# A change to a kernel

A Trainium2 kernel in raw Bass. Each change is traced through the code before it is run; then its result is given, and at the end why.

## The inputs

From the reference program:

~~~python
D_MODEL = 1024
BATCH = 1
SEQ = 256
DEPTH = 1
DEC_BATCH = 8
DEC_SEQ = 1
PAST_LEN = 256
PAGE_SIZE = 128
N_HEADS = 16
N_KV_HEADS = 8
HEAD_DIM = 64
ATT_WIDTH = N_HEADS * HEAD_DIM
KV_WIDTH = N_KV_HEADS * HEAD_DIM
Q_BLOCK = 128
FORGET_BIAS_INIT = 3.0
SSM_EXPAND = 2
D_INNER = SSM_EXPAND * D_MODEL
SSM_HEAD_DIM = 64
SSM_HEADS = D_INNER // SSM_HEAD_DIM
SSM_GROUPS = 4
D_STATE = 128
CONV_WIDTH = 4
CONV_DIM = D_INNER + 2 * SSM_GROUPS * D_STATE
SSD_CHUNK = 128
N_EXPERTS = 16
N_EXPERT_GROUPS = 4
EXPERTS_PER_GROUP = N_EXPERTS // N_EXPERT_GROUPS
TOP_K = 2
D_FF_EXPERT = D_MODEL // 2
IN_SIZES = (ATT_WIDTH, KV_WIDTH, KV_WIDTH, N_HEADS, D_INNER, CONV_DIM, SSM_HEADS, D_MODEL, D_MODEL)
IN_DIM = ATT_WIDTH + 2 * KV_WIDTH + N_HEADS + D_INNER + CONV_DIM + SSM_HEADS + 2 * D_MODEL
EPS = 1e-6
kernel_name = 'fox_ssd_gated_moe_adaln_decode_step'
~~~

The reference program's inputs, by name, type and shape:

~~~text
x_prompt: float32 [1, 256, 1024]
x_sample: float32 [8, 1, 1024]
cache_k: float32 [1, 20, 128, 8, 64]
cache_v: float32 [1, 20, 128, 8, 64]
cache_logf: float32 [1, 20, 128, 16]
state_ssm: float32 [1, 8, 32, 64, 128]
state_conv: float32 [1, 8, 3, 3072]
page_table: int32 [8, 2]
c_prompt: float32 [1, 1024]
c_sample: float32 [8, 1024]
w_mod: float32 [1, 1024, 6144]
b_mod: float32 [1, 6144]
g_norm1: float32 [1, 1024]
g_norm2: float32 [1, 1024]
w_in: float32 [1, 1024, 9264]
b_f: float32 [1, 16]
g_q: float32 [1, 64]
g_k: float32 [1, 64]
conv_w: float32 [1, 4, 3072]
conv_b: float32 [1, 3072]
dt_bias: float32 [1, 32]
a_log: float32 [1, 32]
d_skip: float32 [1, 32]
g_ssm: float32 [1, 2048]
w_pa: float32 [1, 1024, 1024]
w_pb: float32 [1, 2048, 1024]
w_o: float32 [1, 1024, 1024]
w_router: float32 [1024, 16]
b_router: float32 [16]
w_gate: float32 [1, 16, 1024, 512]
w_up: float32 [1, 16, 1024, 512]
w_down: float32 [1, 16, 512, 1024]
~~~

## The kernel

This version passes the check below. Parts that the changes do not touch are left out, as marked.

~~~python
import concourse.bass as bass
from concourse import mybir
from contextlib import ExitStack
F32 = mybir.dt.float32
BF16 = mybir.dt.bfloat16
I32 = mybir.dt.int32
ALU = mybir.AluOpType
ACT = mybir.ActivationFunctionType
AX = mybir.AxisListType
D = 1024
NP, NS = 256, 8
T = NP + NS
NC = NS + 1
KD = D // 128
NH, NKV, HD = 16, 8, 64
PAGE, NPG = 128, 2
KVW = NKV * HD
DI, SH, SG, NST = 2048, 32, 4, 128
CD = DI + 2 * SG * NST
NCB = CD // 128
NXB = DI // 128
HB = SH + NH
NE, EPG, NG, FF = 16, 4, 4, 512
EPS = 1e-6
COL_K, COL_V, COL_F = D, D + KVW, D + 2 * KVW
COL_Z = COL_F + NH
COL_X = COL_Z + DI
COL_DT = COL_X + CD
COL_G = COL_DT + SH
IN_DIM = COL_G + 2 * D
TOK = [(0, 128), (128, 128), (256, NS)]
TURN = (0, 2, 4, 6, 1, 3, 5, 7)
SW = 256
SLOT = KD * SW
NSLOT = 6
WW = 512
NBANK = 7
BLK = 64
XW = 3 + NP + 4 * NS
XO = XW - 3
def build(nc, t):
    ctx = ExitStack()
    with ctx:
        def sb(name, shape, dt=F32):
            return ctx.enter_context(nc.sbuf_tensor(name, shape, dt))
        def sem(name):
            return ctx.enter_context(nc.semaphore(name))
        ring = sb("weight_ring", [128, NSLOT * SLOT])
        xT = sb("x_residual", [128, KD, T])
# ... lines 50 to 82 left out
        modT = uf[:, cuts[4]:cuts[5]].rearrange("p (k n) -> p k n", k=6 * KD)
# ... lines 84 to 114 left out
        ARENA = 14848
        ar = sb("arena", [128, ARENA])
        at = [0]
        def part(n):
            o = at[0]
            at[0] += n
            assert at[0] <= ARENA, at[0]
            return ar[:, o:o + n]
# ... lines 123 to 128 left out
        pb = pbT[:, 0:768].rearrange("p (s k) -> p s k", s=2)
# ... lines 130 to 143 left out
        def ktb(i):
            return ktb_lo[:, i % 5] if i % 5 < 2 else ktb_hi[:, i % 5 - 2]
# ... lines 146 to 160 left out
        dskf = sm2[:, 32:32 + SH]
# ... lines 162 to 193 left out
        def rows3(o, n=NE):
            return mr[:, o:o + 3 * n].rearrange("p (a e) -> p a e", a=3)
# ... lines 196 to 205 left out
        rstd = mr[:, 500:503]
        shdiff = mr[:, 504:568].rearrange("p (c b) -> p c b", c=KD)
        shq = mr[:, 568:576]
        sdiag = mr[0:NS, 576:584]
# ... lines 210 to 215 left out
        banks = [ctx.enter_context(nc.psum_tensor(f"bank{i}", [128, 512], F32)) for i in range(8)]
        sbank = banks[7]
        logits = sbank[:, 320:416].rearrange("p (a e) -> p a e", a=3)
        jobs = [("cT",), ("mc", 0), ("mc", 1), ("xt", 0, 0), ("xt", 0, 1), ("mc", 2), ("xt", 1, 0), ("xt", 1, 1), ("mc", 3)]
        jobs += [("xt", 2, 0), ("xt", 2, 1), ("mc", 4), ("mc", 5), ("ssq", 0), ("mc", 6), ("vecs",)]
        jobs += [("mc", 7), ("mt", 0), ("mt", 1), ("fd",)] + [("k", i) for i in range(4)] + [("q", 0), ("ft",), ("q", 1), ("kn", 0)]
        jobs += [("cst", 0), ("cst", 1), ("q", 2)] + [("kb", i) for i in range(4)] + [("q", 3), ("q", 4), ("qn", 0), ("q", 5)]
        jobs += [("qb", i) for i in range(4)] + [("q", 6), ("q", 7), ("v", 0), ("qn", 1), ("v", 1)]
        jobs += [("qb", i) for i in range(4, 8)] + [("v", 2), ("v", 3)]
        jobs += [("kt", a) for a in range(3)] + [("vt", a) for a in range(3)]
        for c in range(8):
            jobs += [("s", c, 0), ("s", c, 1)]
            if c and c % 2 == 0:
                jobs += [("modt", 1 + c // 2)]
            jobs += [("sc", c, 0), ("sc", c, 1), ("xbc", 3 * c), ("sk", c, 0), ("sk", c, 1),
                     ("xbc", 3 * c + 1), ("pt", c, 0), ("pt", c, 1), ("xbc", 3 * c + 2), ("ss", c), ("o2", c)]
            if c == 7:
                jobs += [("sm",), ("mod", 5), ("ct", 0), ("sp",), ("modt", 5)]
            elif c % 2:
                jobs += [("mod", 2 + c // 2)]
        jobs += [("so", 0), ("ct", 1), ("sx", 0)] + [("z", i) for i in range(4)] + [("so", 1)] + [("bt", a) for a in range(2)]
        jobs += [("bs", 0), ("sx", 1), ("bs", 1)]
        fill = {(0, 1): [("z", 4)], (0, 3): [("z", 5)],
                (0, 5): [("z", 6)], (0, 7): [("z", 7)], (1, 0): [("z", 8), ("zs", 0)],
                (1, 1): [("z", 9)], (1, 2): [("z", 10)], (1, 3): [("z", 11), ("zs", 1)], (1, 4): [("z", 12)],
                (1, 5): [("z", 13), ("zs", 2)], (1, 6): [("z", 14)], (1, 7): [("z", 15), ("zs", 3)]}
        for a in range(2):
            jobs += [("xs", a, g) for g in range(4)]
            if a == 1:
                jobs += [("cx",)]
            jobs += [("cb", a)]
            for b in range(0, 8, 2):
                jobs += [("ab", a, b), ("ab", a, b + 1)]
                for q in range(2):
                    jobs += fill.get((a, b + q), [])
                    if b >= 2:
                        jobs += [("y", a, b + q - 2)]
            jobs += [("y", a, 6), ("y", a, 7)]
        jobs += [("fs", i) for i in range(4)]
        merge = [("g", i) for i in range(16)] + [("pa", i) for i in range(8)]
        for g in range(SG):
            merge.insert(1 + 3 * g, ("yp", g))
        ahead_of = [("g", 0), ("g", 2), ("g", 4), ("g", 7), ("g", 10), ("g", 12), ("g", 14), ("pa", 0)]
        for j in merge:
            if j in ahead_of:
                jobs += [("ssm", ahead_of.index(j))]
            jobs += [j] + ([("ys",)] if j == ("pa", 6) else [])
        jobs += [("yn",), ("sw",)]
        jobs += [("pb", 0), ("sb",)] + [("pb", i) for i in range(1, 4)] + [("shr", i) for i in range(2)] + [("pb", i) for i in range(4, 8)]
        for i in range(8):
            jobs += [("o", i)]
            if i and i % 2 == 0:
                jobs += [("lg", i // 2 - 1)]
        jobs += [("lg", 3), ("lgt",)] + [("hx", a, f) for a in range(3) for f in range(2)] + [("rk",)]
        late = [("yt", a, f) for f in range(2) for a in range(2)] + [("yt", 2, f) for f in range(2)]
        NOBANK = {"mc", "ss", "sm", "ssm", "sc", "lg", "lgt", "zs"}
        bank_of, at_bank = {}, [0] * NBANK
        turned = 5
        for n, j in enumerate([j for j in jobs + late if j[0] not in NOBANK]):
            if j == ("bt", 0):
                turned = 8
            b = (n + turned) % NBANK if j not in late else (5, 6, 4, 0, 1, 2)[late.index(j)]
            at_bank[b] += 1
            bank_of[j] = (b, at_bank[b])
        at_moe = [0] * NBANK
        for j in jobs:
            if j in bank_of:
                at_moe[bank_of[j][0]] += 1
        bank_filled = [sem(f"bank_filled{i}") for i in range(NBANK)]
        bank_read = [sem(f"bank_read{i}") for i in range(NBANK)]
        def slots_of(j):
            k = j[0]
            if k == "mc":
                return [("cond", j[1])]
            if k == "mod":
                return [("mod", 4 * j[1] + i) for i in range(4)]
            if k == "g":
                return [("wide", COL_G + WW * (j[1] // 4), h) for h in range(2)]
# ... lines 294 to 311 left out
        slot_at, slot_count, arrived_at, held_by, before = {}, [0] * NSLOT, {}, {}, {}
# ... lines 313 to 336 left out
        def slot(s):
            r = slot_at[s]
            home = ring[:, r * SLOT:(r + 1) * SLOT] if r < NSLOT else \
                (attT[:].rearrange("p c t -> p (c t)")[:, 0:SLOT] if r == NSLOT else
                 u[:, 12:24, :].rearrange("p c t -> p (c t)")[:, 0:SLOT])
            return home.rearrange("p (k n) -> p k n", k={"cond": 1, "mod": 2, "wide": 4, "pa": 4}.get(s[0], KD))
# ... lines 343 to 347 left out
        head_in = sem("head_vectors_landed")
# ... lines 349 to 404 left out
        shdiff_ready = sem("shift_differences_ready")
# ... lines 406 to 448 left out
        dve_step = sem("dve_step")
# ... lines 450 to 459 left out
        def stepper(eng, own):
            n = {}
            def link(ins, s=own):
                n[s.name] = n.get(s.name, 0) + 1
                ins.then_inc(s, 1)
                eng.wait_ge(s, n[s.name])
            return link
        def filled(eng, j):
            b, n = bank_of[j]
            eng.wait_ge(bank_filled[b], n)
            return banks[b]
        def release(eng, ins, j):
            b, n = bank_of[j]
            ins.then_inc(bank_read[b], 1)
            eng.wait_ge(bank_read[b], n)
        def read_out(eng, j):
            b, n = bank_of[j]
            eng.wait_ge(bank_read[b], n)
# ... lines 478 to 495 left out
        NPAIR = NE // 2
# ... lines 497 to 500 left out
        NMS = len(half)
        def rows_of(s, kind, c):
            w = (512, 512, 1024)[kind]
            if s in quarters:
                return quarters[s][c * w // 1024][:, c * w % 1024:c * w % 1024 + w]
            return half[s][:, c * w:c * w + w]
        def landed_per_use(s):
            return 48 if s // 2 * 2 + 1 in quarters else 32
# ... lines 509 to 511 left out
        def load_no(j, kind, e, h):
            return 4 * turns.index((j, kind)) + 2 * h + e
        def moe_uses(s):
            return len(range(s, 12 * NPAIR, NMS))
        def y_rows(a):
            t0, n = TOK[a]
            return t["y_prompt"].rearrange("o q d -> (o q) d")[t0:t0 + n] if a < 2 else t["y_sample"].rearrange("b o d -> (b o) d")
        def comb_bank(c, last=0):
            return banks[((2, 3, 0, 1, 5, 6, 0, 1), (0, 1, 5, 6, 2, 3, 0, 1), (2, 3, 5, 6, 2, 3, 5, 6))[last][c]]
# ... lines 521 to 523 left out
            def load_small():
                sp.dma_start(wfd[:, :, 0:SH], win[:, :, COL_DT:COL_DT + SH]).then_inc(late_in, 16)
                sp.dma_start(wfd[:, :, SH:HB], win[:, :, COL_F:COL_F + NH]).then_inc(late_in, 16)
            def states_stored(i):
                sp.wait_ge(st_out[i], 16 * len(range(i, NS, 3)))
            def load_half(m):
                (j, kind), h, e, s = turns[m // 4], m // 2 % 2, m % 2, m % NMS
                src = (wg, wu, wdn)[kind][2 * j + e][:, 2048 * h:2048 * h + 2048]
                if s in quarters:
                    for q in range(2):
                        sp.dma_start(quarters[s][q], src[:, 1024 * q:1024 * q + 1024]).then_inc(moe_full[s // 2], 16)
                else:
                    sp.dma_start(half[s], src).then_inc(moe_full[s // 2], 16)
            def load_expert(n):
                for h in range(2):
                    load_half(4 * (n // 2) + 2 * h + n % 2)
            def freed(m, r=0):
                (j, kind), h = turns[m // 4], m // 2 % 2
                if h == 0:
                    sp.wait_ge((gate_half, up_half, down_half)[kind], r * NPAIR + (j + 1))
                else:
                    sp.wait_ge((gate_done, up_done, down_done)[kind],
                               (r * NPAIR + (j + 1)) * 2 if kind == 2 else r * NPAIR + (j + 1))
# ... lines 547 to 590 left out
            def filled_by(job):
                bk, use = bank_of[job]
                sp.wait_ge(bank_filled[bk], use)
# ... lines 594 to 685 left out
            def page(i):
                return pool.value_load(pgs[0:1, bass.ds(i, 1)], min_val=0, max_val=ck.shape[0] - 1)
# ... lines 688 to 738 left out
            def load_state(b):
                if b >= 3:
                    pool.wait_ge(st_out[b % 3], 16 * (b // 3))
                pool.dma_start(sst[b % 3], st_d[b]).then_inc(st_full[b % 3], 16)
# ... lines 743 to 769 left out
            def fetch(r, j):
                pool.wait_ge(idx_ready, r * NPAIR + (j + 1))
                pool.wait_ge(xf_filled, (r * NPAIR + j) * 2 + 1)
                pool.sem_inc(rows_may_move, 1)
                pool.indirect_dma_start(xrow, None, h2_d, bass.IndirectOffsetOnAxis(idx[:, j:j + 1], 0),
                                        bounds_check=T - 1, oob_is_err=False).then_inc(xr_full, 16)
# ... lines 776 to 784 left out
        def _(act):
            link = stepper(act, act_step)
            fn = nc.scalar.activation
            act.dma_start(crow[0:NS, :], t["c_sample"]).then_inc(cond_in, 16)
            act.dma_start(crow[NS:NC, :], t["c_prompt"]).then_inc(cond_in, 16)
            xp = t["x_prompt"].rearrange("o q d -> (o q) d")
            act.dma_start(xin[:, 0, :], xp[0:128, :]).then_inc(x_in, 16)
# ... lines 792 to 801 left out
            for h in range(2):
                act.dma_start(gqk[64 * h:64 * h + 64, 0:1], t["g_q"].rearrange("o d -> d o")).then_inc(head_in, 16)
                act.dma_start(gqk[64 * h:64 * h + 64, 1:2], t["g_k"].rearrange("o d -> d o")).then_inc(head_in, 16)
            act.dma_start(hcol[0:SH, 0:1], t["dt_bias"].rearrange("o d -> d o")).then_inc(head_in, 16)
            act.dma_start(hcol[SH:HB, 0:1], t["b_f"].rearrange("o d -> d o")).then_inc(head_in, 16)
            act.dma_start(hcol[0:SH, 1:2], t["a_log"].rearrange("o d -> d o")).then_inc(head_in, 16)
            act.dma_start(hcol[0:SH, 2:3], t["d_skip"].rearrange("o d -> d o")).then_inc(head_in, 16)
            act.dma_start(brow[:], t["b_router"].rearrange("(o d) -> o d", o=1)).then_inc(head_in, 16)
            def conv_silu(i):
                act.wait_ge(conv_ready, i + 1)
                if i == 12:
                    act.wait_ge(o_k, 48)
                link(fn(u[:, i, 0:NP], cacc[:, i % 2, 0:NP], ACT.Silu))
                link(fn(u[:, i, NP:T], cacc[:, i % 2, NP + 3:XO:4], ACT.Silu), u_ready)
# ... lines 816 to 821 left out
            for j in jobs:
# ... lines 823 to 832 left out
                elif k == "mc":
                    if j[1] == KD - 1:
                        act.wait_ge(cond_used, KD)
                        for h in range(2):
                            fn(condrow[:, 256 * h:256 * h + 256], sbank[:, 256 * h:256 * h + 256], ACT.Copy).then_inc(cond_rows, 1)
                elif k == "mt":
                    act.wait_ge(gsc_ready, j[1] + 1)
# ... lines 840 to 846 left out
                elif k == "fd":
                    read_out(act, j)
                    link(fn(fdw[:, 0, :], fd[:], ACT.Abs))
                    act.wait_ge(head_in, 16 * 9)
                    link(fn(hcol[0:SH, 1:2], hcol[0:SH, 1:2], ACT.Exp))
                    link(fn(fdw[:, 0, :], fdw[:, 0, :], ACT.Exp, scale=-1.0), fd_exp)
# ... lines 853 to 884 left out
                elif k == "s":
                    p = j[2]
                    act.wait_ge(s_max, 2 * j[1] + p + 1)
                    for q, (lo, hi) in enumerate(((0, 128), (128, 384))):
                        link(fn(pb[:, p, lo:hi], pb[:, p, lo:hi], ACT.Exp, bias=sm2[:, 4 * p + q:4 * p + q + 1],
                                accum_out=sm2[:, 4 * p + 2 + q:4 * p + 3 + q]), s_exp if q else act_step)
                elif k == "pt":
# ... lines 892 to 899 left out
                    release(act, fn(xa[:, i % 2, 3 + NP + 3:XW:4], ps[:, NP:T], ACT.Copy), j)
                    if i:
                        conv_silu(i - 1)
                elif k == "sk":
                    b, q = j[1], j[2]
                    release(act, fn(ktb(b)[:, :, 128 * q:128 * q + 128],
                                    ps.rearrange("p (m k) -> p m k", m=4), ACT.Copy), j)
                elif k == "sp":
                    for q in range(NPG):
                        link(fn(psT[:, q, 0:128], ps[:, 128 * q:128 * q + 128], ACT.Copy))
                    release(act, fn(pn[0:NS, 0:128], ps[0:NS, 256:384], ACT.Copy), j)
                elif k == "so":
                    if j[1] == 0:
                        act.dma_start(dskf, t["d_skip"].to_broadcast([128, SH])).then_inc(head_in, 16)
                    act.wait_ge(o_k, 48)
                    release(act, fn(otok[:], ps[:], ACT.Copy), j)
                elif k == "ct":
                    to_s = t["conv_sample"].rearrange("o b w (c p) -> (o b w c) p", p=128)
                    to_p = t["conv_prompt"].rearrange("o b w (c p) -> (o b w c) p", p=128)
                    if j[1] == 0:
                        release(act, fn(ctok[0], ps[:], ACT.Copy), j)
                        act.dma_start(to_s[0:512].rearrange("(r p) c -> p r c", p=128),
                                      ctok[0].rearrange("p (r c) -> p r c", c=128)).then_inc(o_tail, 16)
                    else:
                        fn(ctok[1][0:64, 0:128], ps[0:64, 0:128], ACT.Copy)
                        release(act, fn(ctok[1][0:72, 128:256], ps[0:72, 128:256], ACT.Copy), j)
                        act.dma_start(to_s[512:576], ctok[1][0:64, 0:128]).then_inc(o_tail, 16)
                        act.dma_start(to_p, ctok[1][0:72, 128:256]).then_inc(o_tail, 16)
                elif k == "bs":
                    release(act, fn(wdf[0:NS, 512 * j[1]:512 * j[1] + 512], ps[0:NS, :], ACT.Copy), j)
                    if j[1]:
                        rows = wdf[0:NS, 0:2 * SG * NST].rearrange("b (k g n) -> b k g n", k=2, g=SG)
                        for q in range(2):
                            act.dma_start(bc_d.rearrange("g (b k n) -> b k g n", b=NS, k=2)[:, q], rows[:, q]).then_inc(bs_out, 16)
                        act.wait_ge(u_ready, NCB)
                        act.dma_start(sx_d.rearrange("(c p) b -> p c b", p=128), u[:, 0:NXB, NP:T]).then_inc(bs_out, 16)
                        act.wait_ge(fd_sp, 1)
                        act.dma_start(se_d, ex[:]).then_inc(bs_out, 16)
                elif k == "bt":
                    release(act, fn(btok[:, j[1], :], ps[:], ACT.Copy), j)
                elif k == "cx":
                    release(act, fn(cbx, ps.rearrange("p (g k) -> p g k", g=SG), ACT.Copy), j)
                elif k == "ab":
                    a, b = j[1], j[2]
                    if a == 1:
                        filled(act, j)
                        if b >= 3:
                            filled(act, ("y", 1, b - 3))
                        link(fn(ce[:, b % 3, :], banks[bank_of[j][0]][:], ACT.Exp), et_ready)
                    read_out(act, j)
                    link(fn(wd[:, b % 3, :], wd[:, b % 3, :], ACT.Exp), seg_exp)
# ... lines 951 to 997 left out
                elif k == "o":
# ... lines 999 to 1004 left out
                    act.wait_ge(x_new, i + 1)
                    fn(hT[:, i, 0:NP], xT[:, i, 0:NP], ACT.Copy, scale=gsc[:, i, NS:NC]).then_inc(xgp_ready, 1)
                    act.wait_ge(xs_new, i + 1)
                    if i >= 4:
                        act.wait_ge(lg_done, (i - 4) // 2 + 1)
                    fn(sqr[:, i % 4, :], xT[:, i, :], ACT.Square).then_inc(sq2_ready, 1)
                elif k == "hx":
                    a, f, (t0, n) = j[1], j[2], TOK[j[1]]
# ... lines 1013 to 1017 left out
                elif k == "lgt":
                    act.wait_ge(lg_done, 4)
                    fn(lgs, sbank[:, 0:T], ACT.Copy).then_inc(lgs_ready, 1)
                    act.wait_ge(lgt_done, 1)
                    fn(rw[0][:, 0:2], logits[:, 0:2, NE], ACT.Sqrt, bias=epsc[:], scale=1.0 / D)
# ... lines 1023 to 1028 left out
            def gathered(it, h):
                act.wait_ge(xf_filled, it * 2 + (h + 2))
                for q in range(4):
                    c = 4 * h + q
                    ins = fn(xg[:, c, :], banks[5 + h][:, 128 * q:128 * q + 128], ACT.Identity, bias=shq[:, c:c + 1])
                ins.then_inc(xf_read, 1)
            def put_out(r, j):
                it = r * NPAIR + j
                for q in range(2):
                    act.wait_ge(down_done, it * 2 + (q + 1))
                    if j == NPAIR - 1:
                        fn(last_out[:, 512 * q:512 * q + 512], banks[2 + q][:], ACT.Copy).then_inc(out_ready, 1)
                        continue
                    n = r * (2 * NPAIR - 2) + 2 * j
                    fn(out_parts[0][:, 512 * q:512 * q + 512], banks[2 + q][:], ACT.Copy, scale=wsl[:, j:j + 1])\
                        .then_inc(out_ready, 1)
                    act.wait_ge(rest_ready, n + (q + 1))
                    fn(out_parts[1][:, 512 * q:512 * q + 512], gact, ACT.Copy).then_inc(middle_ready, 1)
            def pair(r, j):
# ... lines 1048 to 1050 left out
                if j:
                    act.wait_ge(parts_ready, r * (2 * NPAIR - 2) + 2 * j)
                fn(gact, banks[0][:], ACT.Silu).then_inc(silu_ready, 1)
                if j + 1 < NPAIR:
                    for h in range(2):
                        gathered(it + 1, h)
                act.wait_ge(actT_done, it + 1)
                fn(aT.rearrange("p k s -> p (k s)"), banks[4][:], ACT.Copy).then_inc(actT_ready, 1)
                put_out(r, j)
            def round_of(r):
                for h in range(2):
                    gathered(r * NPAIR, h)
                for j in range(NPAIR):
                    pair(r, j)
            def finish():
                for j in late[0::2]:
                    ps, (a, f), n = filled(act, j), j[1:], TOK[j[1]][1]
                    release(act, fn(yout[0:n, a, 512 * f:512 * f + 512], ps[0:n, :], ACT.Copy), j)
                    act.dma_start(y_rows(a)[:, 512 * f:512 * f + 512], yout[0:n, a, 512 * f:512 * f + 512]).then_inc(o_y, 16)
# ... lines 1070 to 1081 left out
        def _(dve):
# ... lines 1083 to 1086 left out
            def gain(o, gv):
                return v.scalar_tensor_tensor(gsc[:], modT[:, o:o + KD, :], 1.0,
                                              vec[:, gv:gv + KD].unsqueeze(2).to_broadcast([128, KD, NC]),
                                              ALU.add, ALU.mult)
            def modulated(h):
                def both(x):
                    return x.rearrange("p (x y) n -> p x y n", x=2)[:, :, 2 * h:2 * h + 2, :]
# ... lines 1094 to 1105 left out
            def weigh(a, b):
                dve.wait_ge(seg_exp, 8 * a + b + 1)
                w3 = wd[:, b % 3, :].rearrange("p (h k) -> p h k", h=4)
                link(v.tensor_tensor(w3, w3, cbm[:, b // 2:b // 2 + 1, :].to_broadcast([128, 4, 128]), ALU.mult), w_ready)
            def first_max(src, m, best):
                link(v.tensor_reduce(m, src, AX.X, ALU.max))
                link(v.tensor_tensor(eq, src, m.unsqueeze(2).to_broadcast([128, 3, NE]), ALU.is_equal))
                link(v.tensor_tensor(eq, eq, w16[:].unsqueeze(1).to_broadcast([128, 3, NE]), ALU.mult))
                link(v.tensor_reduce(rw[3], eq, AX.X, ALU.max))
                link(v.tensor_tensor(best, eq, rw[3].unsqueeze(2).to_broadcast([128, 3, NE]), ALU.is_equal))
            def select(r, j, to=sel_bf):
                v.tensor_tensor(to.rearrange("p a (e s) -> p a e s", e=2),
                                iota[:].unsqueeze(1).unsqueeze(1).to_broadcast([128, 3, 2, BLK]),
                                rk1[:, :, 2 * j:2 * j + 2].unsqueeze(3).to_broadcast([128, 3, 2, BLK]),
                                ALU.is_equal).then_inc(sel_ready, 1)
            def route():
                first_max(lg, rw[1], o1)
                link(v.tensor_reduce(og, o1.rearrange("p a (g e) -> p a g e", g=NG), AX.X, ALU.max))
                by_group = [x.rearrange("p a (g e) -> p (a g) e", g=NG) for x in (eq, o1)]
                link(v.tensor_tensor(by_group[0], og.rearrange("p a g -> p (a g)").unsqueeze(2).to_broadcast([128, 3 * NG, EPG]),
                                     by_group[1], ALU.is_equal))
                link(v.scalar_tensor_tensor(lm, eq, -1e30, lg, ALU.mult, ALU.add))
                first_max(lm, rw[2], o2)
                link(v.tensor_tensor(asb[:], o1, o2, ALU.add), asg_ready)
                link(v.tensor_tensor(rw[4], rw[2], rw[1], ALU.subtract), d21_ready)
                link(v.tensor_tensor(eq, o1, o2, ALU.add))
            for j in jobs:
# ... lines 1133 to 1182 left out
                elif k == "fd":
                    ps = filled(dve, j)
                    dve.wait_ge(head_in, 16 * 9)
                    w0, w1, w2 = fdw[:, 0, :], fdw[:, 1, :], fdw[:, 2, :]
                    release(dve, v.tensor_scalar(fd[:], ps[0:HB, 0:T], hcol[:, 0:1], None, ALU.add), j)
# ... lines 1188 to 1229 left out
                elif k in ("kn", "qn"):
                    c0 = 8 if k == "kn" else 4 * j[1]
                    if k == "kn":
                        dve.wait_ge(head_in, 16 * 9)
                    for i in range(4):
                        read_out(dve, (k[0], 4 * j[1] + i))
# ... lines 1236 to 1291 left out
                elif k == "sx":
                    if j[1]:
                        dve.wait_ge(head_in, 16 * 10)
                        for q in range(2):
                            r = slice(64 * q, 64 * q + 64)
# ... lines 1297 to 1315 left out
                elif k == "ab":
                    ps, a, b = filled(dve, j), j[1], j[2]
                    if b > 2 and b % 2:
                        filled(dve, ("y", a, b - 3))
                    if a == 0 and b == 0:
                        dve.wait_ge(bs_out, 64)
                    for i in range(4):
                        h = 4 * b + i
                        if i == 0 and a == 1:
                            dve.wait_ge(et_ready, b + 1)
                        ins = v.tensor_scalar(wd[:, b % 3, 128 * i:128 * i + 128], ps[:, 128 * i:128 * i + 128],
                                              tokc[:, 64 + 32 * a + h:65 + 32 * a + h], 0.0, ALU.subtract, ALU.min)
                    release(dve, ins, j)
                    if b:
                        weigh(a, b - 1)
                elif k == "y":
                    a, b = j[1], j[2]
                    if b == 4:
                        weigh(a, 7)
                    if a == 1 and b == 2:
                        dve.wait_ge(x2_in, 16 * 5)
                        link(v.tensor_tensor(xdt, x2, dq[:, 0:NS].unsqueeze(1).to_broadcast([128, NXB, NS]), ALU.mult), xds_ready)
                    ps = filled(dve, j)
                    for q in range(2):
                        hp, tk = 2 * b + q, slice(128 * a, 128 * a + 128)
                        ins = v.scalar_tensor_tensor(yT[:, hp, tk], u[:, hp, tk], dsk[:, hp:hp + 1],
                                                     ps[:, 128 * q:128 * q + 128], ALU.mult, ALU.add)
                    release(dve, ins, j)
                    if a == 1:
                        dve.wait_ge(z_silu, b // 2 + 1)
                        hp = slice(2 * b, 2 * b + 2)
                        link(v.tensor_tensor(yT[:, hp, 0:NP], yT[:, hp, 0:NP], zb[:, hp, :], ALU.mult), zg_done)
# ... lines 1348 to 1387 left out
                elif k == "yp":
# ... lines 1389 to 1394 left out
                    link(ins, y_ready)
                elif k == "yn":
                    read_out(dve, j)
                    link(v.reciprocal(sm2[:, 32:64], sm2[:, 32:64]))
                    link(v.tensor_tensor(yT[:, :, NP:T], yT[:, :, NP:T],
                                         vec[:, 64:64 + NXB].unsqueeze(2).to_broadcast([128, NXB, NS]), ALU.mult))
                    for g in range(SG):
                        y4 = yT[:, 4 * g:4 * g + 4, NP:T]
                        r4 = sm2[:, 32 + NS * g:40 + NS * g].unsqueeze(1).to_broadcast([128, 4, NS])
                        ins = v.tensor_tensor(y4, y4, r4, ALU.mult)
                    link(ins, y_ready)
                elif k == "pa":
                    ps, i = filled(dve, j), j[1]
                    read_out(dve, ("g", i))
                    release(dve, v.tensor_tensor(gT[:, i, :], gT[:, i, :], ps[:, 0:T], ALU.mult), j)
                elif k == "pb":
                    ps, i = filled(dve, j), j[1]
                    read_out(dve, ("g", 8 + i))
                    release(dve, v.tensor_tensor(gT[:, 8 + i, :], gT[:, 8 + i, :], ps[:, 0:T], ALU.mult), j)
                    link(v.tensor_tensor(gT[:, i, :], gT[:, i, :], gT[:, 8 + i, :], ALU.add), m_ready)
                elif k == "o":
                    ps, i = filled(dve, j), j[1]
                    v.scalar_tensor_tensor(xT[:, i, 0:NP], ps[:, 0:NP], modT[:, 16 + i, NS:NC], xT[:, i, 0:NP],
                                           ALU.mult, ALU.add).then_inc(x_new, 1)
                    release(dve, v.tensor_tensor(sm2[:, 16:24], ps[:, NP:T], modT[:, 16 + i, 0:NS], ALU.mult), j)
                    link(v.tensor_tensor(xT[:, i, NP:T], xT[:, i, NP:T], sm2[:, 16:24], ALU.add), xs_new)
                    v.tensor_tensor(hT[:, i, NP:T], xT[:, i, NP:T], gsc[:, i, 0:NS], ALU.mult).then_inc(xgs_ready, 1)
                elif k == "sw":
                    ps = filled(dve, j)
                    release(dve, v.tensor_copy(shw[0:NC, 1, :], ps[0:NC, 0:NE]), j)
                    link(v.tensor_tensor(shdiff, modT[:, 24:32, 0:NS], modT[:, 24:32, NS:NC].to_broadcast([128, KD, NS]),
                                         ALU.subtract), shdiff_ready)
                    link(v.memset(lg, 0.0))
                    link(gain(32, 56), gsc_ready)
                elif k == "sb":
                    ps = filled(dve, j)
                    release(dve, v.tensor_copy(shw[:, 0, :], ps[:, 0:NE]), j)
                elif k == "lgt":
                    dve.wait_ge(sd_ready, 1)
                    link(v.reciprocal(rstd[:, 0:2], rw[0][:, 0:2]), rstd_ready)
                    link(v.reciprocal(rstd[0:NS, 2:3], rw[0][0:NS, 2:3]), rstd_ready)
                    for a, (t0, n) in enumerate(TOK):
                        ins = v.scalar_tensor_tensor(lg[0:n, a, :], logits[0:n, a, 0:NE], rstd[0:n, a:a + 1],
                                                     shw[0:n, a // 2, :], ALU.mult, ALU.add)
                    link(ins)
                    route()
                elif k == "rk":
                    ps = filled(dve, j)
                    link(v.scalar_tensor_tensor(rk1, ps[:, 0:48].rearrange("p (a e) -> p a e", a=3), 1.0, eq,
# ... lines 1444 to 1447 left out
            def tokens_of(r, j):
                dve.wait_ge(b7_filled, r * NPAIR + (j + 2))
                v.tensor_copy(idf[:, j:j + 1], sbank[:, 0:1])
                v.tensor_scalar(past, sbank[:, 0:1], 0.5, 4096.0, ALU.is_lt, ALU.mult).then_inc(past_ready, 1)
                dve.wait_ge(past_ready, r * (2 * NPAIR) + (2 * j + 1))
                v.tensor_tensor(idf[:, j:j + 1], idf[:, j:j + 1], sbank[:, 1:2], ALU.add).then_inc(past_ready, 1)
                dve.wait_ge(past_ready, r * (2 * NPAIR) + (2 * j + 2))
                v.scalar_tensor_tensor(idx[:, j:j + 1], idf[:, j:j + 1], -1.0, past, ALU.add, ALU.add).then_inc(idx_ready, 1)
            def weights_of(r, j):
                for e in range(2):
                    r0, c0 = BLK * e, 2 + 2 * j + e
                    ins = v.tensor_reduce(wsl[r0:r0 + BLK, j:j + 1], sbank[r0:r0 + BLK, c0:c0 + 2 * NE + 1:NE], AX.X, ALU.add)
                ins.then_inc(b7_read, 1)
            def choice_weights():
                dve.wait_ge(rk_exp, 1)
                link(v.tensor_scalar(rw[6], rw[5], 1.0, None, ALU.add))
                link(v.reciprocal(rw[6], rw[6]))
                link(v.tensor_tensor(rw[7], rw[5], rw[6], ALU.mult))
                link(v.tensor_tensor(cmb, o1, rw[6].unsqueeze(2).to_broadcast([128, 3, NE]), ALU.mult))
                link(v.tensor_tensor(o2, o2, rw[7].unsqueeze(2).to_broadcast([128, 3, NE]), ALU.mult))
                link(v.tensor_tensor(cmb, cmb, o2, ALU.add))
                link(v.tensor_copy(w_parts[0], cmb))
                link(v.tensor_tensor(o2, cmb, w_parts[0], ALU.subtract))
                link(v.tensor_copy(w_parts[1], o2))
                link(v.tensor_tensor(w_parts[2], o2, w_parts[1], ALU.subtract), asg_ready)
            def round_count():
                link(v.tensor_reduce(rw[0][0:1, 0:1], cnt[0:1, :], AX.X, ALU.max))
                link(v.tensor_scalar(thc[0:1, :], thr[:], rw[0][0:1, 0:1], None, ALU.is_lt))
                link(v.tensor_reduce(rw[1][0:1, 0:1], thc[0:1, :], AX.X, ALU.add))
                link(v.tensor_scalar(rounds_sb[:], rw[1][0:1, 0:1], 1.0, None, ALU.add), rk_ready)
            def multiply(it):
                dve.wait_ge(silu_ready, it + 1)
                dve.wait_ge(up_done, it + 1)
                v.tensor_tensor(hact.rearrange("s (k p) -> s p k", k=4), gact.rearrange("s (p k) -> s p k", k=4),
                                banks[1][:].rearrange("s (p k) -> s p k", k=4), ALU.mult).then_inc(act_ready, 1)
            def combined(it, last=0):
                for c in range(KD):
                    dve.wait_ge(comb_filled, it * 8 + (c + 2))
                    v.scalar_tensor_tensor(xT[:, c, 0:NP], comb_bank(c, last)[:, 0:NP], modT[:, 40 + c, NS:NC], xT[:, c, 0:NP],
                                           ALU.mult, ALU.add)
                    v.tensor_tensor(ygs[:, c, :], comb_bank(c, last)[:, NP:T], modT[:, 40 + c, 0:NS], ALU.mult)\
                        .then_inc(comb_read, 1)
                dve.wait_ge(comb_read, it * 8 + 16)
                v.tensor_tensor(xT[:, :, NP:T], xT[:, :, NP:T], ygs, ALU.add).then_inc(samp_added, 1)
            def parts(r, j):
                it, n = r * NPAIR + j, r * (2 * NPAIR - 2) + 2 * j
                for q in range(2):
                    cols = slice(512 * q, 512 * q + 512)
                    dve.wait_ge(out_ready, it * 2 + (q + 1))
                    if q:
                        dve.wait_ge(parts_ready, n + 1)
                    v.scalar_tensor_tensor(gact, banks[2 + q][:], wsl[:, j:j + 1], out_parts[0][:, cols],
                                           ALU.mult, ALU.subtract).then_inc(rest_ready, 1)
                    dve.wait_ge(middle_ready, n + (q + 1))
                    v.tensor_tensor(out_parts[2][:, cols], gact, out_parts[1][:, cols], ALU.subtract).then_inc(parts_ready, 1)
            def round_of(r, first=False):
                select(r, 0)
# ... lines 1505 to 1534 left out
            def finish():
                for j in late[1::2]:
                    ps, (a, f), n = filled(dve, j), j[1:], TOK[j[1]][1]
                    release(dve, v.tensor_copy(yout[0:n, a, 512 * f:512 * f + 512], ps[0:n, :]), j)
# ... lines 1539 to 1550 left out
        def _(pe):
# ... lines 1552 to 1555 left out
            def start(j):
                b, n = bank_of[j]
                if n > 1:
                    pe.wait_ge(bank_read[b], n - 1)
                return banks[b]
            def done(ins, j):
                ins.then_inc(bank_filled[bank_of[j][0]], 1)
            def landed(s):
                pe.wait_ge(slot_full[slot_at[s]], arrived_at[s])
            def flip(out, x):
                k = x.shape[0]
                return tr(out, x, ident[0:k, 0:k])
# ... lines 1568 to 1580 left out
            for j in jobs:
# ... lines 1582 to 1840 left out
                elif k == "sw":
                    pe.wait_ge(router_in, 16)
                    pe.wait_ge(head_in, 16 * 9)
                    for c in range(KD):
                        mm(ps[0:NC, 0:NE], modT[:, 24 + c, :], wr[:, c, :], start=c == 0, stop=False)
# ... lines 1846 to 1849 left out
                elif k == "shr":
                    pe.wait_ge(shdiff_ready, 1)
                    for q in range(4):
                        ins = flip(ps[0:NS, 128 * q:128 * q + 128], shdiff[:, 4 * j[1] + q, :])
# ... lines 1854 to 1893 left out
                elif k == "yp":
                    pe.wait_ge(yp_sq, j[1] + 1)
                    ins = mm(ps[:, 0:NP], onesf[:], u[:, 4 * j[1], 0:NP], start=True, stop=True)
                elif k == "yn":
                    pe.wait_ge(y_sq, 1)
                    ins = mm(ps[:, 0:32], onesf[:], sm2[:, 0:32], start=True, stop=True)
                elif k == "pb":
                    i = j[1]
                    for s in slots_of(j):
                        landed(s)
                    for c in range(NXB):
                        if i == 0 and c == 0:
                            pe.wait_ge(y_ready, SG + 1)
                        w = slot(("pb", i // 2, c // KD))[:, c % KD, 128 * (i % 2):128 * (i % 2) + 128]
                        ins = mm(ps[:, 0:T], w, yT[:, c, :], start=c == 0, stop=c == NXB - 1)
                elif k == "o":
                    i = j[1]
                    s = slots_of(j)[0]
                    landed(s)
                    for c in range(KD):
                        if i == 0:
                            pe.wait_ge(m_ready, c + 1)
                        ins = mm(ps[:, 0:T], slot(s)[:, c, 128 * (i % 2):128 * (i % 2) + 128], gT[:, c, :],
                                 start=c == 0, stop=c == KD - 1)
                elif k == "rk":
                    pe.wait_ge(sd_ready, 2)
                    pe.wait_ge(shdiff_rows, 2)
                    for f in range(2):
                        done(mm(banks[bank_of[("hx", 2, f)][0]][0:NS, :], sdiag, shrow[:, 512 * f:512 * f + 512], start=False,
                                stop=True, skip_group_check=True), ("hx", 2, f))
                    pe.wait_ge(asg_ready, 1)
                    for a in range(4):
                        for b in range(min(a + 1, 3)):
                            n = TOK[b][1]
                            ins = mm(ps[:, NE * a:NE * a + NE], (striu if a == b else onesb)[0:n, :], asb[0:n, b, :],
                                     start=b == 0, stop=b == min(a, 2))
                done(ins, j)
            shifted_at = [bank_of[("hx", 2, f)][0] for f in range(2)]
            assert not {0, 1, 5, 6} & set(shifted_at), shifted_at
            for b in (5, 6):
                pe.wait_ge(bank_read[b], at_moe[b])
            def ids(r, j):
                pe.wait_ge(sel_ready, r * NPAIR + (j + 2))
                pe.wait_ge(b7_read, r * NPAIR + (j + 1))
                for a, (t0, n) in enumerate(TOK):
                    ins = mm(sbank[:, 0:2 + 3 * NE], sel_bf[0:n, a, :], tokw[0:n, a, :], start=a == 0, stop=a == 2)
                ins.then_inc(b7_filled, 1)
            def turn(r, j, h):
                it = r * NPAIR + j
                if h == 0:
# ... lines 1944 to 1949 left out
                for q in range(4):
                    c = 4 * h + q
                    ins = flip(banks[5 + h][:, 128 * q:128 * q + 128], xrow[:, 128 * c:128 * c + 128])
                ins.then_inc(xf_filled, 1)
            def gather():
                pe.wait_ge(xf_read, 2)
                for _ in range(3):
                    mm(banks[5][:, 0:128], xT[:, 0, 0:128], xT[:, 1, 0:128], start=True, stop=True)
                pe.wait_ge(sel_ready, 1)
                for a, (t0, n) in enumerate(TOK):
                    for h in range(2):
                        read_out(pe, ("hx", a, h))
                    for c in range(KD):
                        ins = mm(banks[5 + c // 4][:, 128 * (c % 4):128 * (c % 4) + 128], h2tok[a][0:n, 128 * c:128 * c + 128],
                                 sel[0:n, a, :], start=a == 0 and c % 4 == 0, stop=a == 2, skip_group_check=True)
                        if a == 2 and c % 4 == 3:
                            ins.then_inc(xf_filled, 1)
            def weights(r, j, kind, h):
                ws = []
                for e in range(2):
                    m = load_no(j, kind, e, h)
                    s, use = m % NMS, m // NMS + 1
                    if e == 0:
                        pe.wait_ge(moe_full[s // 2], (r * moe_uses(s) + use) * landed_per_use(s))
                    ws.append([rows_of(s, kind, c) for c in range((4, 4, 2)[kind])])
                return ws
# ... lines 1976 to 1994 left out
            def turn_act(it):
                pe.wait_ge(act_ready, it + 2)
                for q in range(4):
                    ins = flip(banks[4][:, 128 * q:128 * q + 128], hact[:, 128 * q:128 * q + 128])
                ins.then_inc(actT_done, 1)
# ... lines 2000 to 2067 left out
            def finish(n):
                for j in late:
                    a, f, (t0, w) = j[1], j[2], TOK[j[1]]
                    pe.wait_ge(comb_read, n * (8 * NPAIR) + (4 * f + 4))
                    if a == 2:
                        pe.wait_ge(samp_added, n * NPAIR + 1)
                    ps = start(j)
                    for q in range(4):
                        ins = flip(ps[0:w, 128 * q:128 * q + 128], xT[:, 4 * f + q, t0:t0 + w])
                    done(ins, j)
# ... lines 2078 to 2083 left out
OUTS = [("y_prompt", (1, NP, D)), ("y_sample", (NS, 1, D)), ("k_prompt", (1, 1, NP, NKV, HD)),
# ... lines 2085 to 2087 left out
def kernel(**inputs):
# ... lines 2089 to 2093 left out
    for name, x in inputs.items():
        a = np.ascontiguousarray(x)
        arrays["in_" + name] = a
        t[name] = nc.dram_tensor("in_" + name, a.shape, mybir.dt.from_np(a.dtype), kind="ExternalInput").ap()
    for name, shape in OUTS:
        t[name] = nc.dram_tensor("out_" + name, shape, F32, kind="ExternalOutput").ap()
    t["h2_scratch"] = nc.dram_tensor("h2_scratch", (T, D), F32, kind="Internal").ap()
    t["cf_scratch"] = nc.dram_tensor("cf_scratch", (NH, NP), F32, kind="Internal").ap()
    t["sh_scratch"] = nc.dram_tensor("sh_scratch", (1, D), F32, kind="Internal").ap()
    t["bc_scratch"] = nc.dram_tensor("bc_scratch", (SG, NS * 2 * NST), F32, kind="Internal").ap()
    t["sx_scratch"] = nc.dram_tensor("sx_scratch", (DI, NS), F32, kind="Internal").ap()
    t["se_scratch"] = nc.dram_tensor("se_scratch", (SH, 2 * NS + 1), F32, kind="Internal").ap()
# ... lines 2106 to 2109 left out
~~~

## The check

Each version is built for the chip and then run in the instruction-level simulator with its race detector on. The run must end, and the outputs must be finite and agree with the reference within bounds. A version can fail by a data race, a semaphore race, a deadlock, NaN or inf, wrong values, a read of memory that it has not written, or a refusal by the build. The simulator fills memory that was never written with NaN and refuses most reads of bytes that still belong to an earlier tile.

## Change 1, to the kernel above

~~~diff
--- before.py
+++ after.py
@@ -230,12 +230,12 @@
             jobs += [("sc", c, 0), ("sc", c, 1), ("xbc", 3 * c), ("sk", c, 0), ("sk", c, 1),
                      ("xbc", 3 * c + 1), ("pt", c, 0), ("pt", c, 1), ("xbc", 3 * c + 2), ("ss", c), ("o2", c)]
             if c == 7:
-                jobs += [("sm",), ("mod", 5), ("ct", 0), ("sp",), ("modt", 5)]
+                jobs += [("sm",), ("mod", 5), ("sp",), ("modt", 5)]
             elif c % 2:
                 jobs += [("mod", 2 + c // 2)]
-        jobs += [("so", 0), ("ct", 1), ("sx", 0)] + [("z", i) for i in range(4)] + [("so", 1)] + [("bt", a) for a in range(2)]
+        jobs += [("so", 0), ("ct", 0), ("ct", 1), ("sx", 0)] + [("z", i) for i in range(4)] + [("so", 1)] + [("bt", a) for a in range(2)]
         jobs += [("bs", 0), ("sx", 1), ("bs", 1)]
-        fill = {(0, 1): [("z", 4)], (0, 3): [("z", 5)],
+        fill = {(0, 1): [("z", 4)], (0, 2): [("z", 5)],
                 (0, 5): [("z", 6)], (0, 7): [("z", 7)], (1, 0): [("z", 8), ("zs", 0)],
                 (1, 1): [("z", 9)], (1, 2): [("z", 10)], (1, 3): [("z", 11), ("zs", 1)], (1, 4): [("z", 12)],
                 (1, 5): [("z", 13), ("zs", 2)], (1, 6): [("z", 14)], (1, 7): [("z", 15), ("zs", 3)]}
@@ -260,8 +260,8 @@
             if j in ahead_of:
                 jobs += [("ssm", ahead_of.index(j))]
             jobs += [j] + ([("ys",)] if j == ("pa", 6) else [])
-        jobs += [("yn",), ("sw",)]
-        jobs += [("pb", 0), ("sb",)] + [("pb", i) for i in range(1, 4)] + [("shr", i) for i in range(2)] + [("pb", i) for i in range(4, 8)]
+        jobs += [("yn",), ("sw",)] + [("shr", i) for i in range(2)]
+        jobs += [("pb", 0), ("sb",)] + [("pb", i) for i in range(1, 4)] + [("pb", i) for i in range(4, 8)]
         for i in range(8):
             jobs += [("o", i)]
             if i and i % 2 == 0:
@@ -909,8 +909,6 @@
                         link(fn(psT[:, q, 0:128], ps[:, 128 * q:128 * q + 128], ACT.Copy))
                     release(act, fn(pn[0:NS, 0:128], ps[0:NS, 256:384], ACT.Copy), j)
                 elif k == "so":
-                    if j[1] == 0:
-                        act.dma_start(dskf, t["d_skip"].to_broadcast([128, SH])).then_inc(head_in, 16)
                     act.wait_ge(o_k, 48)
                     release(act, fn(otok[:], ps[:], ACT.Copy), j)
                 elif k == "ct":
@@ -920,6 +918,7 @@
                         release(act, fn(ctok[0], ps[:], ACT.Copy), j)
                         act.dma_start(to_s[0:512].rearrange("(r p) c -> p r c", p=128),
                                       ctok[0].rearrange("p (r c) -> p r c", c=128)).then_inc(o_tail, 16)
+                        act.dma_start(dskf, t["d_skip"].to_broadcast([128, SH])).then_inc(head_in, 16)
                     else:
                         fn(ctok[1][0:64, 0:128], ps[0:64, 0:128], ACT.Copy)
                         release(act, fn(ctok[1][0:72, 128:256], ps[0:72, 128:256], ACT.Copy), j)
@@ -1332,7 +1331,7 @@
                     a, b = j[1], j[2]
                     if b == 4:
                         weigh(a, 7)
-                    if a == 1 and b == 2:
+                    if a == 1 and b == 7:
                         dve.wait_ge(x2_in, 16 * 5)
                         link(v.tensor_tensor(xdt, x2, dq[:, 0:NS].unsqueeze(1).to_broadcast([128, NXB, NS]), ALU.mult), xds_ready)
                     ps = filled(dve, j)
@@ -1404,6 +1403,9 @@
                         ins = v.tensor_tensor(y4, y4, r4, ALU.mult)
                     link(ins, y_ready)
                 elif k == "pa":
+                    if j[1] == 0:
+                        link(v.tensor_tensor(shdiff, modT[:, 24:32, 0:NS], modT[:, 24:32, NS:NC].to_broadcast([128, KD, NS]),
+                                             ALU.subtract), shdiff_ready)
                     ps, i = filled(dve, j), j[1]
                     read_out(dve, ("g", i))
                     release(dve, v.tensor_tensor(gT[:, i, :], gT[:, i, :], ps[:, 0:T], ALU.mult), j)
@@ -1422,8 +1424,6 @@
                 elif k == "sw":
                     ps = filled(dve, j)
                     release(dve, v.tensor_copy(shw[0:NC, 1, :], ps[0:NC, 0:NE]), j)
-                    link(v.tensor_tensor(shdiff, modT[:, 24:32, 0:NS], modT[:, 24:32, NS:NC].to_broadcast([128, KD, NS]),
-                                         ALU.subtract), shdiff_ready)
                     link(v.memset(lg, 0.0))
                     link(gain(32, 56), gsc_ready)
                 elif k == "sb":
@@ -1921,6 +1921,8 @@
                     for f in range(2):
                         done(mm(banks[bank_of[("hx", 2, f)][0]][0:NS, :], sdiag, shrow[:, 512 * f:512 * f + 512], start=False,
                                 stop=True, skip_group_check=True), ("hx", 2, f))
+                    for _ in range(4):
+                        mm(ps[:, 128:256], xT[:, 0, 0:128], xT[:, 1, 0:128], start=True, stop=True)
                     pe.wait_ge(asg_ready, 1)
                     for a in range(4):
                         for b in range(min(a + 1, 3)):
@@ -1928,6 +1930,8 @@
                             ins = mm(ps[:, NE * a:NE * a + NE], (striu if a == b else onesb)[0:n, :], asb[0:n, b, :],
                                      start=b == 0, stop=b == min(a, 2))
                 done(ins, j)
+            for _ in range(5):
+                mm(sbank[:, 128:256], xT[:, 0, 0:128], xT[:, 1, 0:128], start=True, stop=True)
             shifted_at = [bank_of[("hx", 2, f)][0] for f in range(2)]
             assert not {0, 1, 5, 6} & set(shifted_at), shifted_at
             for b in (5, 6):
~~~

### Trace

1. Hunks, in the diff's order.
- H1: ("ct",0) leaves c==7 and goes after ("so",0). This changes `bank_of` for sp, modt 5, so 0 and ct 0, and the order of ACT's `otok`/`ctok[0]` copies.
- H2: ("z",5) moves from fill (0,3) to (0,2). Banks of z5 and y(0,0) change.
- H3: ("shr",0..1) move ahead of ("pb",0). Banks of shr, pb 0..3 and sb change; `shdiff_ready`.
- H4/H5: the `dskf` DMA (`sm2[:, 32:64]`, `head_in` +16) moves from ACT "so" 0 to ACT "ct" 0.
- H6: the `xdt` product (`x2_in`, `xds_ready`) moves from y(1,2) to y(1,7).
- H7/H8: the `shdiff` subtract moves from DVE "sw" to DVE ("pa",0).
- H9: four matmuls into `ps[:, 128:256]` of the "rk" bank, reading `xT`.
- H10: five matmuls into `sbank[:, 128:256]` (bank 7) after the job loop.

2. H1–H3, banks. Each move permutes bank-using jobs without changing their number. Take s as the old position of ct 0. The old order was ct0=s, sp=s+1, modt5=s+2, so0=s+3, ct1=s+4. The new order is sp=s, modt5=s+1, so0=s+2, ct0=s+3, ct1=s+4. Positions outside each window are unchanged, so `shifted_at` and its assert see the same banks. Every bank receives as many jobs as before, so `at_moe` is unchanged. `start`, `filled` and `release` all take `(b, n)` from `bank_of`, which is recomputed.

3. H1, SBUF. ACT now writes `otok` (so 0), then `ctok[0]`, then starts the DMA out of `ctok[0]`. The `release` waits for the copy before that DMA. Could `ctok[0]` share bytes with `otok` or `psT`? Their definitions are left out. ("so",1) rewrites `otok` later in both orders.

4. H4/H5, `head_in`. The nine early DMAs are 2×2 + 5 = 9, giving 144; `dskf` is the tenth, giving 160. DVE "sx" 1 waits `head_in >= 16 * 10`. ("ct",0) is one job after ("so",0) on ACT and well before ("sx",1), so the count stays reachable. The waits for 144 in ACT "fd", DVE "fd" and DVE "kn" precede so 0 in the job list. PE "sw" waits for 144 after ("sx",1), as before. The DMA is now issued after the release of the so 0 and ct 0 copies, later than its old place, so every earlier use of `sm2[:, 32:64]` ordered before the old issue is still ordered. The window down to the sx 1 wait only shrinks.

5. H2. For a=0, b=2 the order was ab2, ab3, y0, z5, y1 and is now ab2, ab3, z5, y0, y1. DVE in ab(0,3) waits `filled(("y",0,0))`. Does PE reach y(0,0)? It first runs z5, whose `start` waits for the read of the job seven places earlier, which is ("cb",0) (cb, ab0, ab1, z4, ab2, ab3 lie behind xs(0,3); counting back seven from z5 gives ab3, ab2, z4, ab1, ab0, cb, xs(0,3)). Corrected: the predecessor is xs(0,3), already consumed before any ab. y(0,0) then reuses the bank of cb 0, which is also earlier. DVE ab(0,3) releases nothing that z5 needs through the banks. The z branch and its weight slots are left out. The same z-before-y shape occurs at (1,2), where z10 precedes y(1,0), and the counts close the same way.

6. H6. `xds_ready` is now raised at DVE y(1,7). A consumer on PE or ACT placed before ("y",1,7) could cycle with the `filled(dve, j)` of an earlier DVE job. The jobs between y(1,2) and y(1,7) are ab, z, zs and y; printed ab and y lines carry no `xds_ready` wait. The zs lines and the consumer of `xdt` are left out. The ("fs",i) and ("ssm",i) jobs follow y(1,7). The product still stands behind `x2_in >= 80`.

7. H7/H8. `shdiff = mr[:, 504:568]` is written at ("pa",0), and `shdiff_ready` reaches 1 once. It reads `modT[:, 24:32]`, chunk 3, converted at ("modt",3) with c=4, long before the merge. PE "shr" waits `shdiff_ready >= 1`, and pa 0 precedes it in every engine's list, so there is no cycle. Whether `mr` overlays SSM-phase data is in left-out lines. The subtract has two SBUF inputs, both starting at partition 0, which is legal. Removing it from "sw" drops only its own link; `memset(lg)` follows the release.

8. H9. `ps` comes from `start(j)`, which waits for the previous reader of that bank. Operands are fp32 SBUF `xT`, K=128, M=128, N=128, the form used in `gather`. `xT` is last written in DVE "o", ordered before PE by `xgp_ready`/`lg`, and next in `combined`, behind `comb_filled`. `start=True` clears the bank's written-bits; the Trainium skill, "PSUM — Partial Sum Buffer", says this clears bits, not data. Is an open group in that bank harmed? The six hx jobs and rk hold seven consecutive positions, so rk has its own bank, apart from hx(2,f). The real groups write columns 0:64, each begun with `start=b == 0`. Readers wait on `done(ins, j)`, and matmuls complete in program order ("TensorE: Matmul & The Clock Gate"). Columns 128:256 are disjoint from `ps[:, 0:48]`.

9. H10. Who else touches bank 7 near that time?
- ACT "lgt" copies `sbank[:, 0:T]`, covering 128:256, and increments `lgs_ready`. PE's lgt then fills `logits` (320:416) from `lgs`, in left-out lines.
- ACT reads `logits[..., NE]` for the Sqrt. DVE waits `sd_ready >= 1` after that.
- DVE reads `logits` into `lg`, then `link(ins)`, then `route()`, which raises `asg_ready`.
- PE "rk" waits `sd_ready >= 2` and `asg_ready >= 1` before its matmuls, and the five new ones follow those in queue order.

The DVE read, the ACT Sqrt via `sd_ready`, and through `logits` the `lgs` copy all finish before the new writes. Lines 1023–1028 are left out, so a later ACT read of `logits` in "lgt" is not seen; `sd_ready >= 2` is PE's wait against that stretch.

10. H10, later accesses. The next PE write is `ids` into columns 0:50 with `start=a == 0`. DVE `tokens_of` waits `b7_filled >= r*8 + j + 2`. For r=0, j=0 that is 2, so one increment comes from outside `ids`, in left-out lines; if it is a PE matmul after the loop, program order covers the new writes. `tokens_of` and `weights_of` read columns 0:50 only after an `ids` completion. No accumulation group is open in bank 7 at the loop's end in the printed lines. The values written are finite and never read.

11. Weighing. No printed line gives a fault: counts on `head_in`, `shdiff_ready` and `xds_ready` stay reachable, and bank use counts are preserved. The riskiest new access is the set of five matmuls into `sbank[:, 128:256]`, closed by `pe.wait_ge(asg_ready, 1)` in "rk". Remaining exposure lies mainly in unseen overlays (`ctok[0]`, `mr`, `xdt`), which could show as a data race or as wrong values. The forecast is a pass.

Verdict before the run: it passes the check (chance of passing: 62 in 100).

### Result

The version passed the check.

## Why change 1 passed

A near version failed with a data race:

~~~text
PsumBankConflict: PSUM bank conflict (core 0): DVE READ(bank5) and the earlier PE WRITE(bank5) both use PSUM bank 5, partitions 0-31, and nothing orders them: the earlier instruction is PE instruction #1797 and engine DVE is only synchronized with PE instructions through #1792.
Prior Instruction I-8711 :  PE Matmult out=[dt.float32@bank5_set+128:[[512, 128], [1, 128]]] in=[dt.float32@x_residual_set+264:[[2112, 128], [1, 128]], dt.float32@x_residual_set:[[2112, 128], [1, 128]]] start_tensor_calc=True stop_tensor_calc=True tile_size=(128, 128) tile_position=(0, 0) 
[cut]
~~~

From that version to this one:

~~~diff
--- before.py
+++ after.py
@@ -1932,5 +1932,5 @@
                 done(ins, j)
             for _ in range(5):
-                mm(banks[bank_of[("rk",)][0]][:, 128:256], xT[:, 0, 0:128], xT[:, 1, 0:128], start=True, stop=True)
+                mm(sbank[:, 128:256], xT[:, 0, 0:128], xT[:, 1, 0:128], start=True, stop=True)
             shifted_at = [bank_of[("hx", 2, f)][0] for f in range(2)]
             assert not {0, 1, 5, 6} & set(shifted_at), shifted_at
~~~

The most fragile place is the five matmuls added after the job loop. The rule comes from the Trainium skill, "PSUM — Partial Sum Buffer": two engines on one bank × 32-partition quadrant collide even at disjoint columns, so the guard is per bank. The message agrees.

The near version aimed them at `banks[bank_of[("rk",)][0]][:, 128:256]`, which is `bank5_set+128` in the message. They come after `done(ins, j)`, so `bank_filled` does not cover them. The gap from #1792 to #1797 is five instructions. The reader is likely DVE "rk", which reads `ps[:, 0:48]` after `filled(dve, j)` alone.

This version aims them at `sbank[:, 128:256]`, bank 7, which that read does not touch. DVE's read of `logits` is followed by `link(ins)` and `route()`, which raises `asg_ready`. PE passes `pe.wait_ge(asg_ready, 1)` in "rk" before the five matmuls. ACT's reads of bank 7 in "lgt" are likely covered by `pe.wait_ge(sd_ready, 2)`; its increments are left out. Later DVE reads in `tokens_of` wait on `b7_filled`, which `ids` raises on a later matmul.

The four matmuls into `ps[:, 128:256]` inside "rk" also use the "rk" bank. They hold because they precede the matmul that carries `done(ins, j)`. A run on the chip: not run.

The trace in hindsight. Step 9 decided it, naming `pe.wait_ge(asg_ready, 1)` as the guard on bank 7. Its wording that PE "rk" waits for `asg_ready >= 1` "before its matmuls" is too broad: the two `sdiag` matmuls and the four new ones inside "rk" come before that wait, and only the last groups and the five after the loop follow it.

Step 5 first said z5's predecessor "is ("cb",0)"; it is xs(0,3), seven places back, as the step then corrected. Step 8's remark that columns 128:256 are disjoint from `ps[:, 0:48]` is true but protects nothing, as the near version shows; its `done(ins, j)` argument is the guard.

Steps 3, 5, 6 and 7 rested on left-out lines, step 8 on `ps` coming from `start(j)`, step 9 on where `sd_ready` rises, and step 10 on a guess about the extra `b7_filled` increment. The pass settles these, with the `ctok[0]`, `mr` and `xdt` overlays, for the simulator only.

To carry over. When adding matmuls whose output nobody reads, check the target PSUM bank, not only the columns: the columns must hold nothing still to be read, with `start=True` no accumulation group may be open in the bank on the 32-partition quadrants they write, and the bank's readers must be ordered against them: here, either they come after the wait for the bank's previous reader and before the matmul that carries the bank's filled increment, or they go to a bank whose earlier readers PE has already waited for and whose next reader waits for a later matmul.
